# A change to a kernel

A Trainium2 kernel in raw Bass. Each change is traced through the code before it is run; then its result is given, and at the end why.

## The inputs

From the reference program:

~~~python
D_MODEL = 1024
BATCH = 1
SEQ = 256
DEPTH = 1
CTX_LEN = 256
GRID_W = 64
NORM_EPS = 1e-6
SGU_WIDTH = 1024
SGU_GROUPS = 8
SGU_GROUP_DIM = SGU_WIDTH // SGU_GROUPS
CHUNK = 128
TINY_DIM = 64
ATTN_BLOCK = 128
ROPE_BASE = 10000.0
NA_HEADS = 16
NA_HEAD_DIM = 32
NA_WIDTH = NA_HEADS * NA_HEAD_DIM
NA_ROWS = 8
NA_COLS = 16
N_EXPERTS = 64
TOP_K = 8
EXPERT_FF = 256
SHARED_FF = 256
ROUTE_SCALE = 2.5
EXPERT_BLOCK = 128
COL_U = 0
COL_V = COL_U + SGU_WIDTH
COL_TQ = COL_V + SGU_WIDTH
COL_TK = COL_TQ + TINY_DIM
COL_TV = COL_TK + TINY_DIM
COL_NQ = COL_TV + TINY_DIM
COL_NK = COL_NQ + NA_WIDTH
COL_NV = COL_NK + NA_WIDTH
COL_GA = COL_NV + NA_WIDTH
COL_GB = COL_GA + D_MODEL
IN_WIDTH = COL_GB + D_MODEL
DEPTH_2 = 2
HEAD_DIM = 64
SB_HEADS = 8
MOBA_HEADS = 8
SB_WIDTH = SB_HEADS * HEAD_DIM
MOBA_WIDTH = MOBA_HEADS * HEAD_DIM
SB_Q_BLOCK = 128
MOBA_BLOCK = 256
MOBA_TOPK = 3
MOBA_Q_CHUNK = 128
ROPE_THETA = 500000.0
ROPE_DIM = HEAD_DIM // 4
LN_EPS = 1e-5
def setup_inputs(seed=0):
    out = dict(first_inputs(seed))
    for name, value in second_inputs(seed + 1).items():
        if name != "x":
            out[name + "_2"] = value
    return out
def setup_inputs(seed=0):
    import zlib
    import numpy as np
    out = dict(_drawn_inputs(seed))
    spreads = {}
    factors = {'b_in': 4.1, 'sgu_ln_b': 8.0, 'na_rpb': 21.678}
    for name, (base, spread) in spreads.items():
        noise = np.random.default_rng([zlib.crc32(name.encode()), seed]).standard_normal(out[name].shape)
        drawn = base * np.exp(spread * noise) if base else spread * noise
        out[name] = __import__('jax').numpy.asarray(drawn.astype(out[name].dtype))
    for name, factor in factors.items():
        out[name] = (out[name] * factor).astype(out[name].dtype)
    return out
~~~

## The kernel

This version passes the check below. Parts that the changes do not touch are left out, as marked.

~~~python
from contextlib import ExitStack
import numpy as np
import concourse.bass as bass
from concourse import mybir
ALU = mybir.AluOpType
ACT = mybir.ActivationFunctionType
AX_X = mybir.AxisListType.X
F32 = mybir.dt.float32
F32R = mybir.dt.float32r
I32 = mybir.dt.int32
P = 128
D = 1024
S = 256
TT = S // P
KT = D // P
# ... lines 16 to 20 left out
GROUPS = 8
TINY = 64
# ... lines 23 to 25 left out
E = 64
TOP_K = 8
FF = 256
ROUTE_SCALE = 2.5
CAP = 64
QUAD = 4
PAIRS = E // 2
EXTRA = 2 * CAP
COL_U, COL_V, COL_TQ = 0, D, 2 * D
COL_NQ = COL_TQ + 3 * TINY
# ... lines 36 to 39 left out
H2, DH2 = 8, 64
W2 = H2 * DH2
# ... lines 42 to 45 left out
CHUNK = 512
# ... lines 47 to 52 left out
CONST = {}
# ... lines 54 to 60 stand in the diff
def constants():
    c = np.zeros((P, N_CONST), np.float32)
    def put(name, value):
        at, n = CONST[name]
        c[:, at:at + n] = np.asarray(value, np.float32).reshape(P, n)
# ... lines 66 to 69 left out
    put("future", np.where(k <= q, 0.0, MASKED))
    put("own_future", np.where(k < q, 0.0, MASKED))
    cq, ck = (np.arange(P) % GRID_W)[:, None], np.arange(GRID_W)[None, :]
# ... lines 73 to 78 stand in the diff
    quarter = TINY // 4
# ... lines 80 to 89 left out
class Ring:
    def __init__(self, slots):
        self.slots = list(slots)
        self.at = 0
        self.count = {s: 0 for s in self.slots}
        self.place = {}
        self.owner = {s: None for s in self.slots}
# ... lines 97 to 110 stand in the diff
        self.in_loop = (self.at, [], dict(self.count), dict(self.owner))
    def end_loop(self, iterations):
        at0, keys, start, owner0 = self.in_loop
        first = {}
        for key in keys:
# ... lines 116 to 119 left out
        for s, key in first.items():
            self.before[key] = self.before[key] + [("previous iteration", self.owner[s])]
# ... lines 122 to 133 stand in the diff
    freed_by, sources, order = {}, {}, []
# ... lines 135 to 228 left out
    for name, at in (("qs", 0), ("ks", 1)):
        chunk(("l_in", name), (name, 1), "w_in_2", at * W2)
        for p in range(2):
            long.take((name, p))
# ... lines 233 to 265 stand in the diff
        chunk(("l_wo", n), ("l_wo", n, 1), "w_out_2", n * CHUNK)
# ... lines 267 to 274 left out
    for u, key in enumerate(FFN_UNITS):
        name, pair = key
# ... lines 277 to 282 left out
    banks = {**main.place, **long.place, **hold.place}
    return banks, units, freed_by, sources, order, last_jobs
GATES = [(name, n) for name in ("ga", "gb") for n in range(2)]
# ... lines 286 to 291 stand in the diff
FFN_UNITS.append(("fd", FT // 2 - 1))
# ... lines 293 to 299 stand in the diff
    with ctx:
        def sb(name, *dims, dt=F32):
            return ctx.enter_context(nc.sbuf_tensor(name, [P, *dims], dt))
        sems = {}
        def sem(name):
            if name not in sems:
                sems[name] = ctx.enter_context(nc.semaphore(name))
            return sems[name]
# ... lines 308 to 310 left out
        landed = [sem(f"weights_landed{s}") for s in range(SLOTS)]
        ring = sb("weight_ring", SLOTS, SLOT)
        const = sb("const", N_CONST)
        x = sb("x", TT, D)
        cols = sb("cols", 440)
        counts = sb("counts", 2 * E + 2, dt=I32)
        extra_of = sb("extra_of", 2, dt=I32)
        with nc.sbuf_tensor("arena", [P, ARENA], F32) as arena:
            pass
        split = sb("split", 22528, dt=F32R)
        routed = sb("routed", 5888, dt=F32R)
        def k(name, *dims):
            at, n = CONST[name]
            v = const[:, at:at + n]
            return v
        class Columns:
            def __init__(self):
                self.at = 0
            def take(self, n):
                self.at += n
                assert self.at <= 440
                return cols[:, self.at - n:self.at]
        cc = Columns()
        c_col = cc.take(2 * KT)
        ada_b = cc.take(2 * KT)
        gain = cc.take(KT)
        in_b = cc.take(8)
        bs = cc.take(GROUPS)
# ... lines 339 to 344 left out
        mbn, mbs = cc.take(TT * H2), cc.take(TT * H2)
# ... lines 346 to 348 left out
        def area(at, *dims):
            n = int(np.prod(dims))
            assert at + n <= ARENA
            v = arena[:, at:at + n]
            if len(dims) == 2:
                return v.rearrange("p (a b) -> p a b", b=dims[1])
            if len(dims) == 3:
                return v.rearrange("p (a b c) -> p a b c", b=dims[1], c=dims[2])
            return v
# ... lines 358 to 373 left out
        bias = area(27392, 2, CHUNK)
# ... lines 375 to 391 left out
        weighted = area(10240, 2, TT, P)
# ... lines 393 to 404 stand in the diff
        rope = area(29696, 4, 128)
# ... lines 406 to 422 left out
        def bank(key):
            return psum[banks[key][0]]
        def wait_bank(eng, key, it=0):
            b, n, per = banks[key]
            if n or per:
                eng.wait_ge(bank_free[b], n + it * per)
        def wait_full(eng, key, it=0):
            b, n, per = banks[key]
            eng.wait_ge(bank_full[b], n + 1 + it * per)
        def wait_out(eng, key, it=0):
            b, n, per = banks[key]
            eng.wait_ge(bank_free[b], n + 1 + it * per)
        def full(ins, key):
            ins.then_inc(bank_full[banks[key][0]], 1)
        def out(ins, key):
            ins.then_inc(bank_free[banks[key][0]], 1)
# ... lines 439 to 443 left out
        def wait_weights(eng, key, it=0):
# ... lines 445 to 459 left out
        def overflow(eng, body, after=None):
            eng.wait_ge(sem("counts_ready"), 1)
            most = eng.value_load(counts[0:1, E:E + 1], min_val=0, max_val=S)
# ... lines 463 to 513 left out
            sp.dma_start(loaded_cols, a["cols"]).then_inc(sem("cols_landed"), 16)
# ... lines 515 to 579 left out
        def _(pool):
# ... lines 581 to 604 left out
            for i, (col, n, _) in enumerate(pieces):
# ... lines 606 to 612 left out
                if i >= 2:
                    wait_out(pool, pieces[i - 2][2])
                    pool.dma_start(bias[:, i % 2, 0:n], bcast("b_in", col, n)).then_inc(sem(f"bias_landed{i % 2}"), 16)
# ... lines 616 to 621 left out
            with pool.Fori(0, L2) as layer:
                pool.wait_ge(sem("x_new"), TT + 2 * TT * layer)
# ... lines 624 to 634 stand in the diff
            def turn(dst, src, m=P):
                return nc.tensor.transpose(dst, src, k("ident")[0:m, 0:m])
            def turns(key, pieces_, it=0):
                wait_bank(pe, key, it)
                for j, src in enumerate(pieces_):
                    last = turn(bank(key)[0:src.shape[1], j * P:(j + 1) * P], src)
                full(last, key)
            def turn_pair(key, src, g):
                turns(key, [src[:, t, (2 * g + j) * P:(2 * g + j + 1) * P] for j in range(2) for t in range(TT)])
            def turn_tile(name, src, t, it=0):
                count_ = src.shape[2] // CHUNK
                for half in range(count_):
                    turns(name + (count_ * t + half,), [src[:, t, (4 * half + j) * P:(4 * half + j + 1) * P] for j in range(4)], it)
# ... lines 648 to 650 left out
            def token_major(key, left, t, units_, kts, it=0, cols_=CHUNK, done=True):
                wait_bank(pe, key, it)
                n = 0
                for uk in units_:
                    wait_weights(pe, uk, it)
                    wv = w(uk, kts, cols_)
                    for j in range(kts):
                        last = mm(bank(key)[:, 0:cols_], left[:, n, t * P:(t + 1) * P], wv[:, j, :],
                                  start=(n == 0), stop=(n == kts * len(units_) - 1))
                        n += 1
                full(last, key)
# ... lines 662 to 672 left out
            def both(key):
                return [key + (0,), key + (1,)]
# ... lines 675 to 961 left out
            pe.sem_inc(sem("over_tensor"), 1)
            overflow(pe, products)
            with pe.Fori(0, L2) as layer:
# ... lines 965 to 969 left out
                for name in ("qs", "ks"):
                    for p in range(2):
                        feature_major((name, p), xT, S, both(("l_in", name)), (2 * p, 2 * p + 1), layer)
                for t in range(TT):
                    token_major(("vs", t), xT, t, both(("l_in", "vs")), 4, layer)
# ... lines 975 to 1035 stand in the diff
                token_major(("l_wo", 0, 0), lmT, 0, both(("l_wo", 0)), 4, layer)
                pe.wait_ge(sem("l_merged"), 2 * TT * (layer + 1))
                turn_tile(("l_mT",), lmg, 1, layer)
# ... lines 1039 to 1042 left out
                for t in range(TT):
                    pe.wait_ge(sem("x_new"), TT + t + 1 + 2 * TT * layer)
# ... lines 1045 to 1051 stand in the diff
                            key = ("fg", 2 * pair + f)
# ... lines 1053 to 1063 left out
                    if pair:
                        d = pair - 1
                        u = FFN_UNITS.index(("fd", d))
                        pe.wait_ge(sem("hidden_split"), FT * layer + 2 * pair)
# ... lines 1068 to 1085 left out
        def _(act):
            A = nc.scalar.activation
            def turned(name, dst, halves=2, it=0, tiles=range(TT)):
                for t in tiles:
                    for half in range(halves):
                        key = name + (halves * t + half,)
                        wait_full(act, key, it)
                        out(A(dst[:, 4 * half:4 * half + 4, t * P:(t + 1) * P],
                              bank(key)[:, :].rearrange("p (a b) -> p a b", b=P), ACT.Copy), key)
# ... lines 1095 to 1099 left out
            for g in range(4):
                wait_full(act, ("cT", g))
                for j in range(2):
                    ft = 2 * g + j
                    last = A(hT[:, ft, S:2 * S], bank(("cT", g))[:, j * S:(j + 1) * S], ACT.Identity,
                             bias=mod[:, 2 * ft + 1:2 * ft + 2], scale=mixA[:, 2 * ft + 1:2 * ft + 2])
# ... lines 1106 to 1113 left out
            for t in range(TT):
                act.wait_ge(sem("tiny_max"), t + 1)
                out(A(pr[:, t, :], bank(("ts", t))[:, :], ACT.Exp, bias=small[:, 10 + t:11 + t], scale=TINY ** -0.5,
                      accum_out=small[:, 12 + t:13 + t]), ("ts", t))
# ... lines 1118 to 1122 left out
            for i in range(NA_STEPS + 1):
                if i < NA_STEPS:
# ... lines 1125 to 1127 left out
                    out(A(pr[:, i % 2, :], bank(("ns", i))[:, :], ACT.Exp, bias=cols_na[0][:, i:i + 1],
                          accum_out=cols_na[1][:, i:i + 1]), ("ns", i))
# ... lines 1130 to 1171 left out
            for p in range(PAIRS + 1):
                act.wait_ge(sem("hidden_full"), p + 1)
                A(sil[:, p % 2, :], hidden_bank[:, 0:FF], ACT.Silu).then_inc(sem("sil_done"), 1)
# ... lines 1175 to 1177 left out
                A(hidT[:, p % 2, :], turn_bank[:, S:2 * S], ACT.Copy).then_inc(sem("hidT_done"), 1)
                for n in range(2):
                    act.wait_ge(sem("down_full"), 2 * p + n + 1)
                    A(ys[:, 0, n * CHUNK:(n + 1) * CHUNK], down_banks[n][:, :], ACT.Copy).then_inc(sem("high_done"), 1)
            def silus_over(e, done):
                for f in range(2):
                    act.wait_ge(sem("over_tensor"), 6 * done + 2 + f)
                    A(act_ff[:, f, :], psum[f][:, 0:S], ACT.Silu).then_inc(sem("over_scalar"), 1)
            overflow(act, silus_over)
            for t in range(TT):
                act.wait_ge(sem("sums3"), t + 1)
# ... lines 1189 to 1234 stand in the diff
                    wait_weights(act, (name, pair), layer)
                    if name == "fg" and pair >= 3:
                        act.wait_ge(sem("down_done"), (FT // 2 - 1) * layer + pair - 2)
# ... lines 1238 to 1241 left out
                for t in range(TT):
                    act.wait_ge(sem("l_var"), 2 * TT * layer + t + 1)
                    A(lnv[:, 2 + t:3 + t], lnv[:, t:t + 1], ACT.Sqrt).then_inc(sem("l_root"), 1)
                for g in range(4):
                    wait_full(act, ("l_yT", g), layer)
                    A(xs[:, 0, 4 * (g % 2):4 * (g % 2) + 4, g // 2 * P:(g // 2 + 1) * P],
                      bank(("l_yT", g))[:, :].rearrange("p (a b) -> p a b", b=P), ACT.Copy).then_inc(sem("y_high"), 1)
                for pair in range(FT // 2):
                    if pair < FT // 2 - 1:
                        high(FFN_UNITS.index(("fg", pair + 1)))
                    for f in (2 * pair, 2 * pair + 1):
# ... lines 1253 to 1255 left out
                        A(silu[:, f % 2, :], bank(("fg", f))[:, 0:S], ACT.Silu).then_inc(sem("l_silu"), 1)
# ... lines 1257 to 1265 left out
        def _(dve):
# ... lines 1267 to 1269 left out
            def step(ins, it=0):
                ins.then_inc(own, 1)
                count[0] += 1
                return ins
            def settle(it=None):
                dve.wait_ge(own, count[0] if it is None else count[0] + it * count[2])
# ... lines 1276 to 1331 left out
                    last = V.tensor_scalar(hT[:, ft, 0:S], bank(("xT", g))[:, j * S:(j + 1) * S],
                                           mixA[:, 2 * ft:2 * ft + 1], mod[:, 2 * ft:2 * ft + 1], ALU.mult, ALU.add)
# ... lines 1334 to 1553 left out
                    last = V.tensor_scalar(onehot[:, E // QUAD % 2, t, 0:EXTRA], k("slot"), extra_pos[:, t:t + 1], None, ALU.is_equal)
# ... lines 1555 to 1597 left out
            step(V.tensor_tensor_reduce(biased[:, 0, :], first, k("expert"), 1.0, 0.0, ALU.mult, ALU.add, small[:, 37:38]))
# ... lines 1599 to 1651 left out
            def sums(e, done):
# ... lines 1653 to 1682 left out
            dve.sem_inc(sem("split_ready"), NU)
            with dve.Fori(0, L2) as layer:
                def layer_norm(jobs, g, b, which):
                    for t in range(TT):
# ... lines 1687 to 1694 left out
                        dve.sem_inc(sem("stats_read"), 1)
# ... lines 1696 to 1701 left out
                        dve.wait_ge(sem("l_root"), 2 * TT * layer + TT * which + t + 1)
                        step(V.reciprocal(lnv[:, 2 + t:3 + t], lnv[:, 2 + t:3 + t]))
                        settle(layer)
# ... lines 1705 to 1714 stand in the diff
                def rotate(which, t):
                    v3 = qk[:, which, t, :].rearrange("p (h d) -> p h d", d=DH2)
# ... lines 1717 to 1726 left out
                def filler_out(i):
                    name, n, t = FILLERS[i]
                    key = (name, n, t)
                    if name in ("qm", "km", "vm"):
                        wait_full(dve, key, layer)
                        if name == "vm":
                            out(V.tensor_copy(vm[:, t, :], bank(key)[:, :]), key)
                        else:
                            which = ("qm", "km").index(name)
                            out(V.tensor_scalar(qk[:, which, t, :], bank(key)[:, :], (DH2 ** -0.5, 1.0)[which], None,
# ... lines 1737 to 1820 stand in the diff
                            .then_inc(sem("l_merged"), 1)
                dve.wait_ge(sem("ln_landed"), 64 * (layer + 1))
                def low(u):
                    key = FFN_UNITS[u]
                    dve.wait_ge(sem("high_ready"), NU * layer + u + 1)
                    V.tensor_tensor(ws[:, u % SPLIT_SLOTS, 1, :], ring[:, units.place[key][0], :],
                                    ws[:, u % SPLIT_SLOTS, 0, :], ALU.subtract).then_inc(sem("split_ready"), 1)
# ... lines 1828 to 1888 left out
~~~

## The check

Each version is built for the chip and then run in the instruction-level simulator with its race detector on. The run must end, and the outputs must be finite and agree with the reference within bounds. A version can fail by a data race, a semaphore race, a deadlock, NaN or inf, wrong values, a read of memory that it has not written, or a refusal by the build. The simulator fills memory that was never written with NaN and refuses most reads of bytes that still belong to an earlier tile.

## Change 1, to the kernel above

~~~diff
--- before.py
+++ after.py
@@ -54,7 +54,7 @@
 _at = 0
 for _name, _n in [("ident", P), ("ones", P), ("past01", P), ("future", P), ("own_future", P),
                   ("window", GRID_W), ("zeros", S), ("tcos", TT * 32), ("tsin", TT * 32),
-                  ("pcos", TT * 8), ("psin", TT * 8), ("earlier", P), ("slot", EXTRA), ("expert", E)]:
+                  ("pcos", TT * 8), ("psin", TT * 8), ("earlier", P), ("pair", P), ("slot", EXTRA), ("expert", E)]:
     CONST[_name] = (_at, _n)
     _at += _n
 N_CONST = _at
@@ -73,6 +73,7 @@
     start = np.clip(cq - NA_COLS // 2, 0, GRID_W - NA_COLS)
     put("window", np.where((ck >= start) & (ck < start + NA_COLS), 0.0, MASKED))
     put("earlier", q < k)
+    put("pair", q == k // DH2)
     put("slot", np.broadcast_to(np.arange(1, EXTRA + 1), (P, EXTRA)))
     put("expert", np.broadcast_to(np.arange(E), (P, E)))
     tok = np.arange(S)
@@ -97,14 +98,14 @@
         self.before = {}
         self.in_loop = None
         self.iterations = {}
-    def take(self, key):
-        s = self.slots[self.at % len(self.slots)]
+    def take(self, key, slot=None):
+        s = self.slots[self.at % len(self.slots)] if slot is None else slot
         assert key not in self.place, key
         self.place[key] = (s, self.count[s], 0)
         self.before[key] = [self.owner[s]] if self.owner[s] is not None else []
         self.owner[s] = key
         self.count[s] += 1
-        self.at += 1
+        self.at += slot is None
         if self.in_loop is not None:
             self.in_loop[1].append(key)
     def loop(self):
@@ -122,12 +123,12 @@
         for s in self.slots:
             self.count[s] = start[s] + iterations * (self.count[s] - start[s])
         self.in_loop = None
-HEAD = [2 * j + side for side in range(P // DH2) for j in range(H2 * DH2 // P)]
-ITEMS = [(t, h, CHUNK // (P * (t + 1)), P * (t + 1))
-         for t in range(TT) for h in range(0, H2, CHUNK // (P * (t + 1)))]
-NI = len(ITEMS)
-LAST_OF_TILE = [max(i for i, it in enumerate(ITEMS) if it[0] == t) for t in range(TT)]
+STEPS = [(0, (0, 1, 2, 3)), (1, (0, 1)), (1, (2, 3))]
+NS = len(STEPS)
+LAST_OF_TILE = [0, 2]
+SCORE_BANKS, TURNED_BANKS, FILL_BANKS = (0, 1), (2, 6), (3, 4, 5)
 NA_STEPS = TT * NH
+PASSES = ((0, 0), (0, 1), (1, 0))
 def plan():
     main, long, hold = Ring([0, 1, 2]), Ring([3, 4, 5, 6]), Ring([7])
     units = Ring(range(SLOTS))
@@ -233,33 +234,37 @@
     chunk(("l_in", "vs"), ("vs", 1), "w_in_2", 2 * W2)
     for t in range(TT):
         long.take(("vs", t))
-    for i in range(2 * NI + 2):
-        if i < 2 * NI:
-            main.take(("sc", i))
-        if i < len(FILLERS):
+    filler = 0
+    for p in range(2 * NS):
+        for side in range(2):
+            main.take(("sc", p, side), SCORE_BANKS[side])
+        for i in FILLERS_OF_STEP[p]:
             name, n, t = FILLERS[i]
             if t == 0:
                 chunk(("l_in", name, n), (name, n, 1), "w_in_2", 3 * W2 + FILL_NAMES.index((name, n)) * CHUNK)
-            long.take((name, n, t))
-        if 1 <= i <= 2 * NI:
-            main.take(("wT", i - 1))
-        if i == NI - 1:
-            for name in ("qmT", "kmT"):
-                for p in range(2):
-                    long.take((name, p))
+            long.take((name, n, t), FILL_BANKS[filler % 3])
+            filler += 1
+            if i == FILLERS_OF_STEP[2][0]:
+                for name in ("qmT", "kmT"):
+                    for t in range(TT):
+                        long.take((name, t), FILL_BANKS[filler % 3])
+                        filler += 1
+        for side in range(2):
+            (main, long)[side].take(("wT", p, side), TURNED_BANKS[side])
+    for t in range(TT):
+        long.take(("sums", t), FILL_BANKS[filler % 3])
+        long.take(("spread", t), FILL_BANKS[(filler + 1) % 3])
+        filler += 2
     for b in range(2):
         for t in range(TT):
             hold.take(("o", b, t))
-    for b in range(2):
-        for p in range(2):
-            main.take(("oT", b, p))
     for n in range(2):
         unit(("bs", n), ("bs", n, 1), "half", "w_branch_sb_2", n * CHUNK)
         unit(("bm", n), ("bm", n, 1), "half", "w_branch_moba_2", n * CHUNK)
-    for t in range(TT):
-        for n in range(2):
-            long.take(("bs", n, t))
-            long.take(("bm", n, t))
+    for name in ("bs", "bm"):
+        for t in range(TT):
+            for n in range(2):
+                long.take((name, n, t))
     for g in range(4):
         main.take(("l_mT", g))
     for n in range(2):
@@ -286,6 +291,7 @@
 ROW_OF_CHUNK = [0, 0, 3, 3, 2, 2, 1, 1]
 FILL_NAMES = [("qm", 0), ("km", 0), ("vm", 0), ("gs", 0), ("gs", 1), ("gm", 0), ("gm", 1)]
 FILLERS = [(name, n, t) for name, n in FILL_NAMES for t in range(TT)]
+FILLERS_OF_STEP = ((0, 1, 2), (3, 4, 5), (6, 7), (8, 9), (10, 11), (12, 13))
 FFN_UNITS = [("fg", 0), ("fu", 0)]
 for _pair in range(1, FT // 2):
     FFN_UNITS += [("fg", _pair), ("fu", _pair), ("fd", _pair - 1)]
@@ -293,7 +299,7 @@
 NU = len(FFN_UNITS)
 SPLIT_SLOTS = 4
 LAYER_KEYS = ("l_in", "bs", "bm", "l_wo", "fg", "fu", "fd")
-DVE_STEPS_PER_LAYER = 100
+DVE_STEPS_PER_LAYER = 80
 def build(nc, a):
     banks, units, freed_by, sources, order, last_jobs = plan()
     ctx = ExitStack()
@@ -393,12 +399,13 @@
         xgT = area(18432, 2, KT, QUAD * CAP)
         over_y = area(18432, 2, TT, CHUNK)
         xT = area(0, KT, S)
-        qsT, ksT, vs = area(2048, 4, S), area(3072, 4, S), area(4096, TT, W2)
+        q2 = split[:, 2048:4096].rearrange("p (w f t) -> p w f t", w=2, f=4)
+        k2 = split[:, 7168:9216].rearrange("p (w f t) -> p w f t", w=2, f=4)
+        vs, vm = area(4096, TT, W2), area(9216, TT, W2)
         qk = area(5120, 2, TT, W2)
-        qmT, kmT, vm = area(7168, 4, S), area(8192, 4, S), area(9216, TT, W2)
         gates = area(10240, 2, TT, D)
-        o = area(14336, 2, TT, W2)
-        oT = area(16384, 2, 4 * S)
+        inverse = area(14336, TT, CHUNK)
+        oT = area(16384, 2, 4, S)
         lmg, lmT = area(18432, TT, D), area(20480, KT, S)
         ln = area(22528, 4, D)
         es, rw, wT_ = area(26624, 2, CHUNK), area(27648, 2, CHUNK), area(28672, 2, CHUNK)
@@ -624,11 +631,6 @@
                 for j, name in enumerate(("ln_mix_g_2", "ln_mix_b_2", "ln_ffn_g_2", "ln_ffn_b_2")):
                     row = a[name][layer]
                     pool.dma_start(ln[:, j, :], row.partition_broadcast(P)).then_inc(sem("ln_landed"), 16)
-        def wait_weights_of_item(eng, i, it):
-            if i < NI:
-                eng.wait_ge(sem("stick_weights"), NI * it + i + 1)
-            else:
-                wait_out(eng, ("sc", i), it)
         @block.tensor
         def _(pe):
             mm = nc.tensor.matmul
@@ -975,61 +977,91 @@
                 for name in ("qs", "ks", "vs"):
                     for p in range(2):
                         wait_out(pe, (name, p), layer)
-                for i in range(2 * NI + 2):
-                    if i < 2 * NI:
-                        b = i // NI
-                        if i == NI:
+                def scores(p):
+                    t, fs = STEPS[p % NS]
+                    keys = P * (t + 1)
+                    for side in range(2):
+                        wait_bank(pe, ("sc", p, side), layer)
+                    for j, f in enumerate(fs):
+                        for n, (a_, b_) in enumerate(PASSES):
+                            for side in range(2):
+                                r = slice(side * DH2, (side + 1) * DH2)
+                                last = mm(bank(("sc", p, side))[:, j * keys:(j + 1) * keys], q2[r, a_, f, t * P:(t + 1) * P],
+                                          k2[r, b_, f, 0:keys], start=(n == 0), stop=(n == 2))
+                                if n == 2 and f == fs[-1]:
+                                    full(last, ("sc", p, side))
+                def weights_turn(p):
+                    for side in range(2):
+                        if p < NS:
+                            pe.wait_ge(sem("stick_weights"), 2 * NS * layer + 2 * p + side + 1)
+                        else:
+                            wait_out(pe, ("sc", p, side), layer)
+                        turns(("wT", p, side), [rw[:, side, j * P:(j + 1) * P] for j in range(4)], layer)
+                def weighted_sum(p):
+                    b, (t, fs) = p // NS, STEPS[p % NS]
+                    for side in range(2):
+                        wait_out(pe, ("wT", p, side), layer)
+                    if fs[0] == 0:
+                        wait_bank(pe, ("o", b, t), layer)
+                    val = (vs, vm)[b]
+                    for j, f in enumerate(fs):
+                        for kt in range(t + 1):
+                            at = (j * (t + 1) + kt) * P
+                            for side in range(2):
+                                h = 2 * f + side
+                                last = mm(bank(("o", b, t))[side * DH2:(side + 1) * DH2, f * P:(f + 1) * P],
+                                          val[:, kt, h * DH2:(h + 1) * DH2], wT_[:, side, at:at + P],
+                                          start=(kt == 0), stop=(kt == t))
+                    if fs[-1] == 3:
+                        last.then_inc(sem("values_summed"), 1)
+                def sums_turn(t):
+                    pe.wait_ge(sem("mb_inverse"), TT * layer + t + 1)
+                    wait_bank(pe, ("sums", t), layer)
+                    for f in range(4):
+                        at = t * H2 + 2 * f
+                        last = turn(bank(("sums", t))[0:2, f * P:(f + 1) * P], mbs[:, at:at + 2])
+                    full(last, ("sums", t))
+                def sums_spread(t):
+                    wait_out(pe, ("sums", t), layer)
+                    wait_bank(pe, ("spread", t), layer)
+                    full(mm(bank(("spread", t))[:, :], k("pair")[0:2, :], inverse[0:2, t, :], start=True, stop=True), ("spread", t))
+                def filler(i):
+                    name, n, t = FILLERS[i]
+                    token_major((name, n, t), xT, t, both(("l_in", name, n)), 4, layer)
+                for p in range(2 * NS):
+                    if p == NS:
+                        for t in range(TT):
                             for name in ("qmT", "kmT"):
-                                for p in range(2):
-                                    wait_out(pe, (name, p), layer)
-                            for t in range(TT):
-                                wait_out(pe, ("vm", 0, t), layer)
-                        t, h0, nh, keys = ITEMS[i % NI]
-                        q, kk = ((qsT, ksT), (qmT, kmT))[b]
-                        wait_bank(pe, ("sc", i), layer)
-                        for j in range(nh):
-                            h = HEAD[h0 + j]
-                            r = h % 2 * DH2
-                            last = mm(bank(("sc", i))[:, j * keys:(j + 1) * keys], q[r:r + DH2, h // 2, t * P:(t + 1) * P],
-                                      kk[r:r + DH2, h // 2, 0:keys], start=True, stop=True)
-                        full(last, ("sc", i))
-                    if i < len(FILLERS):
-                        name, n, t = FILLERS[i]
-                        token_major((name, n, t), xT, t, both(("l_in", name, n)), 4, layer)
-                    if 1 <= i <= 2 * NI:
-                        wait_weights_of_item(pe, i - 1, layer)
-                        turns(("wT", i - 1), [rw[:, (i - 1) % 2, j * P:(j + 1) * P] for j in range(4)], layer)
-                    if i >= 2:
-                        b, (t, h0, nh, keys) = (i - 2) // NI, ITEMS[(i - 2) % NI]
-                        wait_out(pe, ("wT", i - 2), layer)
-                        if h0 == 0:
-                            wait_bank(pe, ("o", b, t), layer)
-                        val = (vs, vm)[b]
-                        kts = keys // P
-                        for j in range(nh):
-                            h, to = HEAD[h0 + j], (h0 + j) * DH2
-                            for kt in range(kts):
-                                at = (j * kts + kt) * P
-                                last = mm(bank(("o", b, t))[:, to:to + DH2], wT_[:, i % 2, at:at + P],
-                                          val[:, kt, h * DH2:(h + 1) * DH2], start=(kt == 0), stop=(kt == kts - 1))
-                        last.then_inc(sem("item_summed"), 1)
-                    if i == NI - 1:
+                                wait_out(pe, (name, t), layer)
+                            wait_out(pe, ("vm", 0, t), layer)
+                    scores(p)
+                    if p:
+                        weighted_sum(p - 1)
+                    filler(FILLERS_OF_STEP[p][0])
+                    if p == NS - 1:
                         pe.wait_ge(sem("roped"), 2 * TT * (layer + 1))
                         for which, name in enumerate(("qmT", "kmT")):
                             for t in range(TT):
-                                turn_tile((name,), qk[:, which], t, layer)
-                for b in range(2):
+                                turns((name, t), [qk[:, which, t, j * P:(j + 1) * P] for j in range(4)], layer)
+                    if p == NS + 1:
+                        sums_turn(0)
+                    for i in FILLERS_OF_STEP[p][1:]:
+                        filler(i)
+                    if p == NS + 1:
+                        sums_spread(0)
+                    weights_turn(p)
+                sums_turn(1)
+                weighted_sum(2 * NS - 1)
+                for b, name in enumerate(("bs", "bm")):
                     for t in range(TT):
-                        wait_out(pe, ("o", b, t), layer)
-                        turn_tile(("oT", b), o[:, b], t, layer)
-                for b in range(2):
-                    for p in range(2):
-                        wait_out(pe, ("oT", b, p), layer)
-                ot = [oT[:, b, :].rearrange("p (f t) -> p f t", t=S) for b in range(2)]
-                for t in range(TT):
-                    for n in range(2):
-                        token_major(("bs", n, t), ot[0], t, [("bs", n)], 4, layer)
-                        token_major(("bm", n, t), ot[1], t, [("bm", n)], 4, layer)
+                        if b == 0:
+                            pe.wait_ge(sem("o_left"), TT * layer + t + 1)
+                        else:
+                            pe.wait_ge(sem("o_right"), TT * layer + t + 1)
+                        for n in range(2):
+                            token_major((name, n, t), oT[:, b], t, [(name, n)], 4, layer)
+                            if (b, t, n) == (0, 0, 0):
+                                sums_spread(1)
                 pe.wait_ge(sem("l_merged"), 2 * TT * layer + 2)
                 turn_tile(("l_mT",), lmg, 0, layer)
                 wait_tile(("l_mT",), 0, 2, layer)
@@ -1045,7 +1077,6 @@
                     turn_tile(("l_yT",), x, t, layer)
                 for g in range(4):
                     wait_out(pe, ("l_yT", g), layer)
-                PASSES = ((0, 0), (0, 1), (1, 0))
                 for pair in range(FT // 2 + 1):
                     if pair < FT // 2:
                         for f in range(2):
@@ -1189,46 +1220,78 @@
                 A(small[:, 34 + t:35 + t], small[:, 32 + t:33 + t], ACT.Sqrt).then_inc(sem("roots3"), 1)
             with act.Fori(0, L2) as layer:
                 turned(("l_xT",), xT, 2, layer)
-                for p in range(2):
-                    wait_full(act, ("ks", p), layer)
-                    out(A(ksT[:, 2 * p:2 * p + 2, :].rearrange("p a b -> p (a b)"), bank(("ks", p))[:, :], ACT.Copy), ("ks", p))
-                for i in range(2 * NI + 3):
-                    if 1 <= i <= len(FILLERS):
-                        name, n, t = FILLERS[i - 1]
-                        if name in ("gs", "gm"):
-                            wait_full(act, (name, n, t), layer)
-                            out(A(gates[:, ("gs", "gm").index(name), t, n * CHUNK:(n + 1) * CHUNK],
-                                  bank((name, n, t))[:, :], ACT.Exp, scale=-1.0), (name, n, t))
-                    if 2 <= i <= 2 * NI + 1:
-                        j = i - 2
-                        wait_full(act, ("wT", j), layer)
-                        act.wait_ge(sem("item_summed"), 2 * NI * layer + j - 1) if j >= 2 else None
-                        out(A(wT_[:, j % 2, :], bank(("wT", j))[:, :], ACT.Copy), ("wT", j))
-                    if i == NI:
-                        for name, dst in (("qmT", qmT), ("kmT", kmT)):
-                            turned((name,), dst, 1, layer)
-                    if i < NI:
-                        wait_full(act, ("sc", i), layer)
-                        A(es[:, i % 2, :], bank(("sc", i))[:, :], ACT.Abs).then_inc(sem("abs_ready"), 1)
-                        act.wait_ge(sem("abs_ready"), NI * layer + i + 1)
-                        A(es[:, i % 2, :], es[:, i % 2, :], ACT.Exp, scale=-1.0).then_inc(sem("exp_done"), 1)
-                        act.wait_ge(sem("exp_done"), NI * layer + i + 1)
-                        A(es[:, i % 2, :], es[:, i % 2, :], ACT.Ln, bias=1.0).then_inc(sem("ln_done"), 1)
-                    if NI <= i < 2 * NI:
-                        t, h0, nh, keys = ITEMS[i - NI]
-                        act.wait_ge(sem("mb_max"), NI * layer + i - NI + 1)
-                        if i >= 2:
-                            wait_full(act, ("wT", i - 2), layer)
-                        for j in range(nh):
-                            hh = t * H2 + h0 + j
-                            last = A(rw[:, i % 2, j * keys:(j + 1) * keys], bank(("sc", i))[:, j * keys:(j + 1) * keys],
-                                     ACT.Exp, bias=mbn[:, hh:hh + 1], accum_out=mbs[:, hh:hh + 1])
-                        out(last, ("sc", i))
-                    if 1 <= i <= NI:
-                        act.wait_ge(sem("log_weights"), NI * layer + i)
-                        A(rw[:, (i - 1) % 2, :], rw[:, (i - 1) % 2, :], ACT.Exp).then_inc(sem("stick_weights"), 1)
-                for b in range(2):
-                    turned(("oT", b), oT[:, b, :].rearrange("p (f t) -> p f t", t=S), 1, layer)
+                for name, dst, scale in (("qs", q2, DH2 ** -0.5), ("ks", k2, 1.0)):
+                    for p in range(2):
+                        wait_full(act, (name, p), layer)
+                        A(dst[:, 0, 2 * p:2 * p + 2, :].rearrange("p a b -> p (a b)"), bank((name, p))[:, :], ACT.Copy,
+                          scale=scale).then_inc(sem("heads_high"), 1)
+                def gate_out(i):
+                    name, n, t = FILLERS[i]
+                    if name in ("gs", "gm"):
+                        wait_full(act, (name, n, t), layer)
+                        out(A(gates[:, ("gs", "gm").index(name), t, n * CHUNK:(n + 1) * CHUNK], bank((name, n, t))[:, :],
+                              ACT.Copy), (name, n, t))
+                def sums_out(t):
+                    wait_full(act, ("sums", t), layer)
+                    out(A(inverse[0:2, t, :], bank(("sums", t))[0:2, :], ACT.Copy), ("sums", t))
+                def weights_out(p):
+                    for side in range(2):
+                        wait_full(act, ("wT", p, side), layer)
+                        out(A(wT_[:, side, :], bank(("wT", p, side))[:, :], ACT.Copy), ("wT", p, side))
+                def values_out(p):
+                    b, t = p // NS, STEPS[p % NS][0]
+                    if p % NS in LAST_OF_TILE:
+                        act.wait_ge(sem("values_summed"), 2 * TT * layer + TT * b + t + 1)
+                        ins = A(oT[:, b, :, t * P:(t + 1) * P], bank(("o", b, t))[:, :].rearrange("p (f q) -> p f q", q=P), ACT.Copy)
+                        out(ins, ("o", b, t))
+                        if b == 0:
+                            wait_out(act, ("o", b, t), layer)
+                            act.sem_inc(sem("o_left"), 1)
+                for p in range(2 * NS):
+                    t, fs = STEPS[p % NS]
+                    keys = P * (t + 1)
+                    if p < NS:
+                        at = 2 * NS * layer + 2 * p
+                        for side in range(2):
+                            wait_full(act, ("sc", p, side), layer)
+                            A(es[:, side, :], bank(("sc", p, side))[:, :], ACT.Abs).then_inc(sem("abs_ready"), 1)
+                        for side in range(2):
+                            act.wait_ge(sem("abs_ready"), at + side + 1)
+                            A(es[:, side, :], es[:, side, :], ACT.Exp, scale=-1.0).then_inc(sem("exp_done"), 1)
+                        for side in range(2):
+                            act.wait_ge(sem("exp_done"), at + side + 1)
+                            A(es[:, side, :], es[:, side, :], ACT.Ln, bias=1.0).then_inc(sem("ln_done"), 1)
+                    else:
+                        for side in range(2):
+                            act.wait_ge(sem("mb_max"), 2 * NS * layer + 2 * (p - NS) + side + 1)
+                            for j, f in enumerate(fs):
+                                hh = t * H2 + 2 * f + side
+                                last = A(rw[:, side, j * keys:(j + 1) * keys], bank(("sc", p, side))[:, j * keys:(j + 1) * keys],
+                                         ACT.Exp, bias=mbn[:, hh:hh + 1], accum_out=mbs[:, hh:hh + 1])
+                            out(last, ("sc", p, side))
+                    if p:
+                        values_out(p - 1)
+                    gate_out(FILLERS_OF_STEP[p][0])
+                    if p == NS - 1:
+                        for name, dst in (("qmT", q2), ("kmT", k2)):
+                            for t in range(TT):
+                                wait_full(act, (name, t), layer)
+                                A(dst[:, 0, :, t * P:(t + 1) * P], bank((name, t))[:, :].rearrange("p (f q) -> p f q", q=P),
+                                  ACT.Copy).then_inc(sem("heads_high"), 1)
+                    if p < NS:
+                        for side in range(2):
+                            act.wait_ge(sem("log_weights"), at + side + 1)
+                            A(rw[:, side, :], rw[:, side, :], ACT.Exp).then_inc(sem("stick_weights"), 1)
+                    if p == NS + 1:
+                        sums_out(0)
+                    for i in FILLERS_OF_STEP[p][1:]:
+                        gate_out(i)
+                    weights_out(p)
+                sums_out(1)
+                values_out(2 * NS - 1)
+                for t in range(TT):
+                    for b in range(2):
+                        A(gates[:, b, t, :], gates[:, b, t, :], ACT.Sigmoid).then_inc(sem("gates_ready"), 1)
                 turned(("l_mT",), lmT, 2, layer)
                 def high(u):
                     name, pair = FFN_UNITS[u]
@@ -1705,10 +1768,13 @@
                         V.scalar_tensor_tensor(out=x[:, t, :], in0=x[:, t, :], scalar=lnv[:, 2 + t:3 + t],
                                                in1=b, op0=ALU.mult, op1=ALU.add).then_inc(sem("x_new"), 1)
                     dve.wait_ge(sem("x_new"), 2 * TT * layer + TT * (which + 2))
-                for p in range(2):
-                    wait_full(dve, ("qs", p), layer)
-                    out(V.tensor_scalar(qsT[:, 2 * p:2 * p + 2, :].rearrange("p a b -> p (a b)"), bank(("qs", p))[:, :],
-                                        DH2 ** -0.5, None, ALU.mult), ("qs", p))
+                for i, (name, dst, scale) in enumerate((("qs", q2, DH2 ** -0.5), ("ks", k2, 1.0))):
+                    for p in range(2):
+                        dve.wait_ge(sem("heads_high"), 8 * layer + 2 * i + p + 1)
+                        cut = (slice(None), slice(2 * p, 2 * p + 2))
+                        out(V.scalar_tensor_tensor(out=dst[:, 1][cut].rearrange("p a b -> p (a b)"), in0=bank((name, p))[:, :],
+                                                   scalar=scale, in1=dst[:, 0][cut].rearrange("p a b -> p (a b)"),
+                                                   op0=ALU.mult, op1=ALU.subtract), (name, p))
                 for t in range(TT):
                     wait_full(dve, ("vs", t), layer)
                     out(V.tensor_copy(vs[:, t, :], bank(("vs", t))[:, :]), ("vs", t))
@@ -1737,84 +1803,92 @@
                                                 ALU.mult), key)
                             wait_out(dve, key, layer)
                             rotate(which, t)
-                    else:
-                        wait_out(dve, key, layer)
-                        g = gates[:, ("gs", "gm").index(name), t, n * CHUNK:(n + 1) * CHUNK]
-                        step(V.tensor_scalar(g, g, 1.0, None, ALU.add))
-                        settle(layer)
-                        step(V.reciprocal(g, g))
                 def heads_of(ap, nh):
                     return ap.rearrange("p (h k) -> p h k", h=nh)
-                def stick_b(i):
-                    t, h0, nh, keys = ITEMS[i]
-                    e_, r_ = es[:, i % 2, :], rw[:, i % 2, :]
-                    z = bank(("sc", i))[:, :]
-                    dve.wait_ge(sem("ln_done"), NI * layer + i + 1)
+                def stick_b(p, side):
+                    t, fs = STEPS[p]
+                    nh, keys = len(fs), P * (t + 1)
+                    e_, r_ = es[:, side, :], rw[:, side, :]
+                    z = bank(("sc", p, side))[:, :]
+                    dve.wait_ge(sem("ln_done"), 2 * NS * layer + 2 * p + side + 1)
                     step(V.scalar_tensor_tensor(out=e_, in0=z, scalar=0.0, in1=e_, op0=ALU.max, op1=ALU.add))
                     settle(layer)
                     diag = heads_of(e_, nh)[:, :, keys - P:keys]
                     step(V.tensor_tensor(diag, diag, k("past01").unsqueeze(1).to_broadcast([P, nh, P]), ALU.mult))
                     settle(layer)
-                    if i >= 2:
-                        wait_full(dve, ("wT", i - 2), layer)
+                    if p:
+                        wait_full(dve, ("wT", p - 1, side), layer)
                     for j in range(nh):
                         back = slice((j + 1) * keys - 1, j * keys - 1 if j else None, -1)
                         step(V.tensor_tensor_scan(r_[:, back], e_[:, back], k("zeros")[:, 0:keys], 0.0, ALU.add, ALU.add))
                     settle(layer)
-                    out(V.tensor_tensor(r_, z, r_, ALU.subtract), ("sc", i))
-                    wait_out(dve, ("sc", i), layer)
+                    out(V.tensor_tensor(r_, z, r_, ALU.subtract), ("sc", p, side))
+                    wait_out(dve, ("sc", p, side), layer)
                     diag = heads_of(r_, nh)[:, :, keys - P:keys]
                     V.tensor_tensor(diag, diag, k("own_future").unsqueeze(1).to_broadcast([P, nh, P]), ALU.add)\
                         .then_inc(sem("log_weights"), 1)
-                def block_max(i):
-                    t, h0, nh, keys = ITEMS[i]
-                    key = ("sc", NI + i)
+                def block_max(p, side):
+                    t, fs = STEPS[p - NS]
+                    nh, keys = len(fs), P * (t + 1)
+                    key = ("sc", p, side)
                     wait_full(dve, key, layer)
                     diag = heads_of(bank(key)[:, :], nh)[:, :, keys - P:keys]
                     step(V.tensor_tensor(diag, diag, k("future").unsqueeze(1).to_broadcast([P, nh, P]), ALU.add))
                     settle(layer)
-                    hh = t * H2 + h0
-                    step(V.tensor_reduce(mbn[:, hh:hh + nh], heads_of(bank(key)[:, :], nh), AX_X, ALU.max))
+                    hh = t * H2 + 2 * fs[0] + side
+                    most = mbn[:, hh:hh + 2 * nh - 1:2]
+                    step(V.tensor_reduce(most, heads_of(bank(key)[:, :], nh), AX_X, ALU.max))
                     settle(layer)
-                    V.tensor_scalar(mbn[:, hh:hh + nh], mbn[:, hh:hh + nh], -1.0, None, ALU.mult).then_inc(sem("mb_max"), 1)
-                def attention_out(b, t):
-                    dve.wait_ge(sem("item_summed"), 2 * NI * layer + NI * b + LAST_OF_TILE[t] + 1)
-                    key = ("o", b, t)
-                    side = P // DH2
-                    dst = o[:, b, t, :].rearrange("p (j s d) -> p s j d", s=side, d=DH2)
-                    src = bank(key)[:, :].rearrange("p (s j d) -> p s j d", s=side, d=DH2)
-                    if b == 0:
-                        out(V.tensor_copy(dst, src), key)
-                        return
+                    V.tensor_scalar(most, most, -1.0, None, ALU.mult).then_inc(sem("mb_max"), 1)
+                def invert(t):
+                    for p in range(NS, 2 * NS):
+                        if STEPS[p - NS][0] == t:
+                            for side in range(2):
+                                wait_out(dve, ("sc", p, side), layer)
                     ms = mbs[:, t * H2:(t + 1) * H2]
-                    step(V.reciprocal(ms, ms))
-                    settle(layer)
-                    n = H2 // side
-                    for s_ in range(side):
-                        last = V.tensor_tensor(dst[:, s_], src[:, s_],
-                                               ms[:, s_ * n:(s_ + 1) * n].unsqueeze(2).to_broadcast([P, n, DH2]), ALU.mult)
-                        if s_ == 0:
-                            step(last)
-                    out(last, key)
-                for i in range(2 * NI + 3):
-                    if 1 <= i <= len(FILLERS):
-                        filler_out(i - 1)
-                    if NI <= i < 2 * NI:
-                        block_max(i - NI)
-                    if 1 <= i <= NI:
-                        stick_b(i - 1)
-                    for b in range(2):
-                        for t in range(TT):
-                            if i == NI * b + LAST_OF_TILE[t] + 3:
-                                attention_out(b, t)
+                    V.reciprocal(ms, ms).then_inc(sem("mb_inverse"), 1)
+                def normalise(t):
+                    wait_out(dve, ("o", 1, t), layer)
+                    wait_full(dve, ("spread", t), layer)
+                    cut = oT[:, 1, :, t * P:(t + 1) * P]
+                    out(V.tensor_tensor(cut, cut, bank(("spread", t))[:, :].rearrange("p (f q) -> p f q", q=P), ALU.mult), ("spread", t))
+                    wait_out(dve, ("spread", t), layer)
+                    dve.sem_inc(sem("o_right"), 1)
+                for p in range(2 * NS):
+                    for side in range(2):
+                        if p < NS:
+                            stick_b(p, side)
+                        else:
+                            block_max(p, side)
+                    if p == NS + 1:
+                        invert(0)
+                    for n, i in enumerate(FILLERS_OF_STEP[p]):
+                        filler_out(i)
+                    if p == NS - 1:
+                        for i, (name, dst) in enumerate((("qmT", q2), ("kmT", k2))):
+                            for t in range(TT):
+                                dve.wait_ge(sem("heads_high"), 8 * layer + 4 + 2 * i + t + 1)
+                                out(V.tensor_tensor(dst[:, 1, :, t * P:(t + 1) * P],
+                                                    bank((name, t))[:, :].rearrange("p (f q) -> p f q", q=P),
+                                                    dst[:, 0, :, t * P:(t + 1) * P], ALU.subtract), (name, t))
+                    if p == NS + 1:
+                        normalise(0)
+                invert(1)
                 settle(layer)
+                def gated(b, name, n, t):
+                    g = gates[:, b, t, n * CHUNK:(n + 1) * CHUNK]
+                    wait_full(dve, (name, n, t), layer)
+                    dve.wait_ge(sem("gates_ready"), 2 * TT * layer + 2 * t + b + 1)
+                    out(V.tensor_tensor(g, bank((name, n, t))[:, :], g, ALU.mult), (name, n, t))
+                gated(0, "bs", 0, 0)
+                normalise(1)
+                gated(0, "bs", 1, 0)
+                gated(0, "bs", 0, 1)
+                gated(0, "bs", 1, 1)
                 for t in range(TT):
                     for n in range(2):
                         c = slice(n * CHUNK, (n + 1) * CHUNK)
-                        for b, name in enumerate(("bs", "bm")):
-                            wait_full(dve, (name, n, t), layer)
-                            g = gates[:, b, t, c]
-                            out(V.tensor_tensor(g, bank((name, n, t))[:, :], g, ALU.mult), (name, n, t))
+                        gated(1, "bm", n, t)
                         wait_out(dve, ("bs", n, t), layer)
                         wait_out(dve, ("bm", n, t), layer)
                         V.tensor_tensor(lmg[:, t, c], gates[:, 0, t, c], gates[:, 1, t, c], ALU.add)\
~~~

### Trace

1. Hunks in order.
- Constants: new "pair" table (128 columns of `const`).
- `Ring.take` gains `slot`; `self.at += slot is None`.
- `ITEMS`/`HEAD` give way to `STEPS` (NS = 3), `LAST_OF_TILE`, `SCORE_BANKS` (0, 1), `TURNED_BANKS` (2, 6), `FILL_BANKS` (3, 4, 5).
- `plan`: explicit banks for sc, wT, fillers, qmT/kmT, new "sums" and "spread"; oT removed; bs then bm.
- `FILLERS_OF_STEP`; `DVE_STEPS_PER_LAYER` 80.
- Arena: q2/k2 move into `split`; `inverse` and `oT` replace o.
- Pool helper removed.
- Tensor: scores in three passes, weights_turn, weighted_sum, sums_turn, sums_spread, new step loop.
- Scalar: high halves, gate copies, sums_out, values_out, Sigmoid.
- Vector: low halves, stick_b/block_max by side, invert, normalise, gated.

2. Does 80 agree with the number of `step` calls? Formerly 6 items; now 3 steps by 2 sides, also 6. Scans before: 4+4+2·4 = 16; now 4·2 + 2·2·2 = 16. `block_max` keeps 2 per item. Removed: 8 gate fillers by 2 steps = 16, and `attention_out` for b=1, 2 per tile by 2 tiles = 4. 100 − 20 = 80, so the constant is right.

3. Are the score matmuls legal and ordered? Side 0 uses partitions 0-63 and bank 0; side 1 uses partitions 64-127 and bank 1. The PSUM page of the Trainium skill says different row tiles must not write one bank at the same time; the banks differ. In one bank, head pair j finishes its three passes before j+1 starts, so the later start clears only bits of finished columns. That closes.

4. Weighted sum: output partitions `side * DH2` onward, columns f·128. Both sides share bank 7 but write different quadrants, and a start clears only the quadrants written. For t=1 the order kt0/s0, kt0/s1, kt1/s0, kt1/s1 therefore keeps both partial sums. The row f, partition side·64+d is feature (2f+side)·64+d, which matches `oT[:, b]` as the left operand of `token_major`.

5. Is `wT_` rewritten while read? `weights_out(p)` waits for full of ("wT", p, side), whose transposes the tensor queue issues after `weighted_sum(p - 1)`. The PSUM page states that matmuls complete in program order. It is safe. `rw` is guarded by `wait_full(dve, ("wT", p - 1, side), layer)`, and on the scalar side by the preceding `weights_out`.

6. Does the reuse of q2/k2 at p = 2 overtake scores(2)? The scalar write waits for full of (qmT, t), issued after scores(2). `heads_high` gets 4 increments for qs/ks and 4 for qmT/kmT, so 8·layer + 4 + 2i + t + 1 counts correctly. It closes there; the other users of `split` are left out.

7. Now the bank order. `wait_bank` waits for `bank_free[b]` to reach n, the number of takes of that bank before the key. Hence the order of takes in `plan` must be the order of issue, bank by bank. The counter `filler` by hand:
- fillers 0..5: 0..5;
- filler 6: 6; qmT 0, 1: 7, 8; kmT 0, 1: 9, 10; filler 7: 11;
- fillers 8, 9: 12, 13; fillers 10, 11: 14, 15; fillers 12, 13: 16, 17;
- after the loop: ("sums", 0): 18; ("spread", 0): 19; ("sums", 1): 20; ("spread", 1): 21.

With `FILL_BANKS[filler % 3]`: bank 3 holds counters 0, 3, 6, 9, 12, 15, 18, 21; bank 4 holds 1, ..., 16, 19; bank 5 holds 2, ..., 17, 20.

8. So ("sums", 0) is on bank 3 behind counter 15, which is filler 11, ("gm", 0, 1). Its n counts that filler's release. When does the tensor queue issue the two? In the step loop at p = NS + 1 = 4:
- `scores(4)`, `weighted_sum(3)`, `filler(FILLERS_OF_STEP[p][0])` = filler 10;
- `if p == NS + 1: sums_turn(0)`;
- `for i in FILLERS_OF_STEP[p][1:]: filler(i)` = filler 11.

`sums_turn(0)` thus does `wait_bank(pe, ("sums", t), layer)` for a release of filler 11 before filler 11 is issued on the same queue.

9. Can another increment fill the count? Let B be the releases of bank 3 owed by takes before the loop of steps. By that point fillers 0, 3, 6, kmT 0 and filler 8 have been issued on it: B + 5 releases at most. The take of ("sums", 0) has n = B + 6. Each of these keys has one `out`: the vector engine in `filler_out` or the q/k low halves, the scalar engine in `gate_out`. ("vm", 0, t) and the rest are single as well. The scalar engine's release of filler 11 is in `gate_out(11)`, which first waits for the full of filler 11. Nothing adds the missing one.

10. Do later users of bank 3 come from another queue? Only the tensor engine fills the banks, and the waits lie on its own queue. The scalar queue meanwhile stands in `sums_out(0)` at p = 4, waiting for the full of ("sums", 0); the vector queue ends up waiting for fillers or for the spread. All three stay put, in the first layer iteration. In a key's place `end_loop` changes only the per-iteration share, and iteration 0 uses n alone as far as `wait_bank` shows; its lines 116 to 119, which fill `first` among other things, are left out.

11. The next one repeats the pattern: ("spread", 0), counter 19, is on bank 4 behind filler 12 (counter 16), yet `sums_spread(0)` is issued at p = 4 and filler 12 at p = 5. Even past the first block, the queue would stop here.

12. Remaining places. `invert` waits for the releases of the Exp writes before `V.reciprocal(ms, ms)`, and `mb_inverse` guards the transposes. `inverse[0:2, t, :]` is written by `sums_out` before the spread, and k("pair") rows 0-1 pick side 0 and side 1. `normalise` waits for both `("o", 1, t)` and the spread. Gate Copy to Sigmoid on the scalar engine has no direct wait, though `sums_out(1)` comes behind bank 5's release of filler 13. All but `invert(0)` and the `mb_inverse` wait of `sums_turn(0)` are past the stop in any case. SBUF growth is 512 bytes per partition for "pair"; the total cannot be formed from the printed lines.

13. Weighing: the circular wait of steps 8 and 9 is certain on every schedule, since the queue order is fixed and the count cannot be met. No certain race appears before it, and no illegal operand was found. The forecast is a deadlock in the first layer, with the tensor queue waiting at `sums_turn(0)`; the left-out lines of `end_loop` are the small remaining doubt.

Verdict before the run: it deadlocks (chance of passing: 4 in 100).

### Result

The version deadlocked.

~~~text
DeadlockException: Deadlock detected!
simulate(): machine quiescent with 15 timeline(s) still parked — deadlock:
  Core 0: PE waits for ACT, ACT waits for PE.
  The program has branches, so an instruction said to be still to come may never run.
  Core 0: PE is stuck at I-5542 (Matmult, kernel.py:638): bank_free3 (Sem111) is 19 and must be >= 20. ACT I-8200 (Activation, kernel.py:1232) adds 1 on each pass of its loop, and ACT is stuck in that loop at I-8268; 12 more instructions would add to it.
  Core 0: ACT is stuck at I-8268 (Activation, kernel.py:1236): bank_full3 (Sem103) is 19 and must be >= 21. PE I-5081 (Matmult, kernel.py:671) adds 1 on each pass of its loop, and PE is stuck in that loop at I-5542; 12 more instructions would add to it.
  Core 0: PL is stuck at I-10955 (FusedRegOps, just before kernel.
~~~

## Trying a fix

Step 8 found it. PE at line 638 is `sums_turn(0)` and lacks release 20 of `bank_free3`, filler 11's; ACT at 1236 is `sums_out(0)`. `plan` must take "sums" and "spread" in issue order, including step 11's spread and ("spread", 1), which is issued after ("bs", 0, 0).

~~~diff
--- before.py
+++ after.py
@@ -250,10 +250,12 @@
                         long.take((name, t), FILL_BANKS[filler % 3])
                         filler += 1
+            for name, at in (("sums", 0), ("spread", 1)):
+                if i == FILLERS_OF_STEP[NS + 1][at]:
+                    long.take((name, 0), FILL_BANKS[filler % 3])
+                    filler += 1
         for side in range(2):
             (main, long)[side].take(("wT", p, side), TURNED_BANKS[side])
-    for t in range(TT):
-        long.take(("sums", t), FILL_BANKS[filler % 3])
-        long.take(("spread", t), FILL_BANKS[(filler + 1) % 3])
-        filler += 2
+    long.take(("sums", 1), FILL_BANKS[filler % 3])
+    filler += 1
     for b in range(2):
         for t in range(TT):
@@ -266,4 +268,6 @@
             for n in range(2):
                 long.take((name, n, t))
+                if (name, t, n) == ("bs", 0, 0):
+                    long.take(("spread", 1), FILL_BANKS[filler % 3])
     for g in range(4):
         main.take(("l_mT", g))
~~~

Counters 14 to 21 become filler 10, sums 0, filler 11, spread 0, fillers 12 and 13, sums 1, spread 1, as issued, so every `wait_bank` counts only earlier work. Filler 13 moves to bank 4, but `values_out(5)` still follows later scalar copies before the Sigmoid. No count or space changes. The risk is a fault that the stop hid, in the left-out users of `split` or the weight ring. Chance of passing: 80 in 100.

The patched version passed the check.

The pass confirms that the two hunks together cure the fault; neither was run alone, and the patched version was not run on a chip. Engine order, bank totals and the change's design stay, so nothing is given up. The bank waits pair other keys than before: filler 12, for one, now waits for the release of ("sums", 0) on bank 3. Filler 13 now sits on bank 4, so step 12's link through bank 5 to `sums_out(1)` no longer holds; the passing run shows no race in its place. No further printed place needs mending.

## Why change 1 failed

The rule comes from `wait_bank`: n counts the takes of that bank before the key, so a bank's takes must follow its issue order. Before the change, `plan` took fillers and "wT" keys in the order in which the tensor loop issued them. A chip would be harmed too (not run): the wait is the kernel's own, and the Trainium skill's page "Debugging Trainium Hangs" lists unsatisfiable semaphore waits as a cause.

The trace in hindsight. Steps 7 to 9 decided it; the message's counts put B at 14. Step 1's "Pool helper" is a misnomer, since the removed `wait_weights_of_item` stands outside the Pool function and its printed call passes `pe`. The result settles step 13's doubt about the left-out lines of `end_loop`: they supply no help. Step 11's second stop, ("spread", 0) behind filler 12, was never reached; the patched version takes ("spread", 0) before filler 12. Step 6 left other users of `split` open; the failing run does not settle that, and the patched version's pass shows no fault there.

To carry over. When keys get explicit slots in a planner that counts earlier takes of a bank, list each bank's keys in take order and again in the issuing queue's order; a key that waits for one issued behind it on that queue deadlocks.
